# A change to a kernel

A Trainium2 kernel in Tile. Each change is traced through the code before it is run; then its result is given, and at the end why.

## The inputs

From the reference program:

~~~python
D_MODEL = 1024
BATCH = 1
SEQ = 1024
DEPTH = 1
MLA_HEADS = 8
QK_NOPE = 64
QK_ROPE = 32
V_DIM = 64
Q_LORA = 384
KV_LORA = 256
ROPE_BASE = 10000.0
Q_BLOCK = 128
MLA_OUT = MLA_HEADS * V_DIM
RWKV_HEADS = 8
RWKV_HEAD = 64
RWKV_DIM = RWKV_HEADS * RWKV_HEAD
DECAY_LORA = 64
AAA_LORA = 64
GATE_LORA = 128
LNX_EPS = 64e-5
N_DIR = 2
N_BRANCH = 2
MLA_IN = Q_LORA + KV_LORA + QK_ROPE
RWKV_IN = 3 * RWKV_DIM + N_DIR * DECAY_LORA + N_DIR * AAA_LORA + GATE_LORA
GATE_IN = N_BRANCH * D_MODEL
IN_DIM = MLA_IN + RWKV_IN + GATE_IN
N_GROUPS = 4
EXPERTS_PER_GROUP = 8
N_EXPERTS = N_GROUPS * EXPERTS_PER_GROUP
TOP_K = 2
D_EXPERT = 256
MOE_BLOCK = 128
NORM_EPS = 1e-6
DEPTH_2 = 2
N_MIXERS = 2
HEAD_DIM = 64
N_Q_HEADS = D_MODEL // HEAD_DIM
N_KV_HEADS = N_Q_HEADS // 4
GQA_GROUP = N_Q_HEADS // N_KV_HEADS
WINDOW = 128
BLOCK = 128
ROT_DIM = HEAD_DIM // 4
ROPE_THETA = 500000.0
LRU_WIDTH = D_MODEL
LRU_BLOCKS = 4
LRU_BLOCK_W = LRU_WIDTH // LRU_BLOCKS
CONV_WIDTH = 4
def setup_inputs(seed=0):
    out = dict(first_inputs(seed))
    for name, value in second_inputs(seed + 1).items():
        if name != "x":
            out[name + "_2"] = value
    return out
def setup_inputs(seed=0):
    import zlib
    import numpy as np
    out = dict(_drawn_inputs(seed))
    spreads = {}
    factors = {'q_norm_g': 8.0,
     'kv_norm_g': 8.0,
     'k_k': 62.824,
     'lnx_g': 29.592,
     'lnx_b': 29.685,
     'gate_b': 8.0,
     'router_group_b': 23.763,
     'router_expert_b': 27.484,
     'attn_sink_2': 64.0,
     'lru_b_rgate_2': 56.771,
     'lru_b_igate_2': 33.373,
     'w_up': 3.797,
     'a0': 4.512,
     'k_a': 6.872,
     'r_k': 3.189,
     'norm_ffn_g': 6.366}
    for name, (base, spread) in spreads.items():
        noise = np.random.default_rng([zlib.crc32(name.encode()), seed]).standard_normal(out[name].shape)
        drawn = base * np.exp(spread * noise) if base else spread * noise
        out[name] = __import__('jax').numpy.asarray(drawn.astype(out[name].dtype))
    for name, factor in factors.items():
        out[name] = (out[name] * factor).astype(out[name].dtype)
    return out
~~~

## The kernel

This version passes the check below. Parts that the changes do not touch are left out, as marked.

~~~python
from contextlib import ExitStack
import numpy as np
import concourse.bass as bass
import concourse.tile as tile
from concourse import mybir
F32 = mybir.dt.float32
F32R = mybir.dt.float32r
BF16 = mybir.dt.bfloat16
I32 = mybir.dt.int32
AF = mybir.ActivationFunctionType
OP = mybir.AluOpType
AX = mybir.AxisListType
T = 1024
D = 1024
KD = D // 128
NPAIR = 4
CH = 64
# ... lines 18 to 72 left out
def _vectors(i):
    cols, o = [], 0
    def add(name, a):
# ... lines 76 to 79 left out
        cols.append(a)
# ... lines 81 to 92 left out
def arrays(i):
# ... lines 94 to 101 left out
    order = list(range(1536, 1920))
    for p in range(4):
        for s in range(3):
            order += [512 * s + 128 * p + c for c in range(128)]
    idx = [RW0 + c for c in order] + list(range(640))
# ... lines 107 to 121 left out
    for h in range(8):
        n, r, w = wq[:, h, :64], wq[:, h, 64:], wq[:, h, sw]
        hq.append(np.concatenate([r, w, n] if h % 2 else [n, r, w], 1))
# ... lines 125 to 164 left out
    a["w13"] = _chunks(np.concatenate([i["w1"][0], i["w3"][0]], 2))
    a["w2"] = np.ascontiguousarray(i["w2"][0].reshape(32, 2, 128, 1024).transpose(0, 2, 1, 3)).reshape(32, 128, 2048)
    return a
class Prog:
    def __init__(self, tc, A):
        self.tc, self.nc, self.A = tc, tc.nc, A
    def consts(self, pool, temp):
        nc = self.nc
        tiles = []
        for p, n in ((temp, "cstb"), (pool, "cst")):
            t = p.tile([128, self.A[n].shape[1]], F32, name=n)
            nc.sync.dma_start(t, self.A[n])
            tiles.append(t)
# ... lines 178 to 214 left out
    def v(self, name, j=None):
        o, n = VOFF[name]
        if j is None:
            return self.vec[:, o:o + n]
        return self.vec[:, o + j:o + j + 1]
    def split(self, hi, lo, src):
        return self.nc.scalar.activation(hi, src, AF.Copy), self.nc.vector.tensor_sub(lo, src, hi.bitcast(F32))
# ... lines 222 to 233 left out
    def mm3(self, ps, lh, ll, rh, rl, first, last):
        t = self.nc.tensor
        t.matmul(ps, lh, rh, start=first, stop=False)
        t.matmul(ps, lh, rl, start=False, stop=False)
        t.matmul(ps, ll, rh, start=False, stop=last)
    def order(self, later, first):
        self.tc.add_manual_dep(later.ins, first.ins.name, mybir.DependencyInfo(
            mybir.DependencyClass.NoSync, mybir.DependencyReason.DATA), reason="one accumulation at a time")
# ... lines 242 to 264 left out
def s1(P, hpool, wpool, psum, dbg=None):
    nc, A = P.nc, P.A
# ... lines 267 to 281 left out
def z_tile(P, spool, psum, hT, m, use):
    nc = P.nc
    hh, hl = hT
    raw = spool.tile([128, KD, 128], F32, name="w_raw", bufs=1)
    nc.sync.dma_start(raw, P.A["w_in"][m].rearrange("p (k c) -> p k c", c=128))
    wh = spool.tile([128, KD, 128], F32R, name="w_hi")
    wl = spool.tile([128, KD, 128], F32R, name="w_lo")
    P.split(wh, wl, raw)
# ... lines 290 to 295 left out
def phase_a(P, zpool, spool, psum, hT, after=lambda j: None):
# ... lines 297 to 310 left out
    for m in range(37):
# ... lines 312 to 323 left out
        elif m < 20:
# ... lines 325 to 337 left out
            src = pt[:, 0:16].rearrange("p (b o) -> p b o", o=2)[:, :, 0]
            if j in (0, 3):
                nc.vector.tensor_copy(P.sms[:, w], src)
            else:
                nc.vector.tensor_add(P.sms[:, w], P.sms[:, w], src)
# ... lines 343 to 367 left out
class Rwkv:
    def __init__(self, P, pool, big, tmp, pc):
        self.P, self.pool, self.big, self.tmp, self.pc = P, pool, big, tmp, pc
# ... lines 371 to 379 left out
    def own(self, dram, pool, psw):
# ... lines 381 to 387 left out
        for b in range(4):
            t = pool.tile([128, NH, 128], F32, name=f"bd{b}", bufs=1)
            self.P.nc.gpsimd.memset(t, 0.0)
            self.bd.append(t)
    def ps(self, u=None):
        if not isinstance(u, int):
            return (self.pc if u is None else u).tile([128, 2, 512], F32, name="pc")[:, 0]
# ... lines 395 to 400 left out
    def load(self, name, src, g):
        t = self.t(name)
        self.P.nc.sync.dma_start(t, src[:, HT * g:HT * g + HT])
        return t
# ... lines 405 to 407 left out
    def stats(self, src, scale, u=None):
        P, nc, ps = self.P, self.P.nc, self.ps(u)
        for b in range(4):
            nc.tensor.matmul(ps[:, 2 * b:2 * b + 2], src[:, 128 * b:128 * b + 128], P.c("h2"), start=True, stop=True)
# ... lines 412 to 415 left out
        P, nc, ps = self.P, self.P.nc, self.ps(u)
# ... lines 417 to 422 left out
    def keys(self, p, g):
        P, nc, tmp = self.P, self.P.nc, self.tmp
        k = self.load("k", P.zr[3 * p + 1], g)
# ... lines 426 to 435 left out
        P, nc, ps = self.P, self.P.nc, self.ps(0)
# ... lines 437 to 455 left out
    def gram(self, lb, AR, da, mask, dr):
        P, nc = self.P, self.P.nc
        for g in range(2):
# ... lines 459 to 464 left out
            if mask is None:
# ... lines 466 to 469 left out
    def prep(self, p, d, g):
        P, nc, pool, tmp = self.P, self.P.nc, self.pp, self.pp
# ... lines 472 to 492 left out
        W = self.t("t0")
        nc.scalar.activation(W, cum, AF.Exp, scale=-CDEC)
# ... lines 495 to 497 left out
        k = self.load("k", P.zr[3 * p + 1], tg)
        kn = self.load("nkk", P.kn[p], tg)
# ... lines 500 to 505 left out
        r = self.load("r", P.zr[3 * p], tg)
# ... lines 507 to 521 left out
        v = self.load("v", P.zr[3 * p + 2], tg)
# ... lines 523 to 537 left out
    def inverse(self, p):
        P, nc, pool = self.P, self.P.nc, self.pp
# ... lines 540 to 546 left out
        at = lambda u, h, b: slice(32 * u + 16 * h + 8 * b, 32 * u + 16 * h + 8 * b + 8)
        for u in units:
            for h, b in part:
                nc.sync.dma_start(Ld[at(u, h, b)], L[u, rows(h, b), :, 32 * b:32 * b + 32].rearrange("j c t -> c j t"))
# ... lines 551 to 562 left out
        for u in units:
# ... lines 564 to 569 left out
            for x, t in ((0, Xn), (1, XT)):
                for h, b in part:
                    nc.sync.dma_start(t[rows(h, b), :, 32 * b:32 * b + 32], E[at(u, h, b), x].rearrange("c i j -> i c j"))
# ... lines 573 to 584 left out
    def finish(self, p, g, u=None):
        P, nc, tmp = self.P, self.P.nc, self.tmp
        y, y1 = self.load("y0", P.yd[p], g), self.load("y1", P.yd[4 + p], 1 - g)
# ... lines 588 to 600 left out
        ks, k1 = self.load("kds", P.kd[2 * p], g), self.load("kd1", P.kd[2 * p + 1], 1 - g)
        nc.vector.tensor_add(ks, ks, k1[:, ::-1])
        bo = self.load("r", P.zr[3 * p], g)
        v = self.load("v", P.zr[3 * p + 2], g)
        sg = self.load("sgd", P.sgd, g)
# ... lines 606 to 616 left out
def rwkv_chain(P, pool, psum, p):
# ... lines 618 to 621 left out
    def mm(ps, terms):
        last = [None, None]
        n = len(terms(0))
        for x in range(n):
            for u in U2:
                l, r = terms(u)[x]
                for h in range(2):
                    i = nc.tensor.matmul(ps[h2[h], h, 64 * u:64 * u + 64], l[h2[h]], r[h2[h]],
                                         start=(x == 0 and u == 0), stop=(x == n - 1), skip_group_check=True)
                    if last[h] is not None:
                        P.order(i, last[h])
# ... lines 633 to 636 left out
    for c in range(NCH):
# ... lines 638 to 642 left out
        A, Rr = (R[:, :, 128 * o + CH * m:128 * o + CH * m + CH] for m in range(2))
# ... lines 644 to 646 left out
        if S is not None:
# ... lines 648 to 652 left out
        mm(ps, lambda u: ([(A[:, u], S[:, u])] if S is not None else []) + [(LA[:, u], VT[:, u])])
# ... lines 654 to 658 left out
        if c < NCH - 1:
# ... lines 660 to 662 left out
            for h in range(2):
                src = ps[h2[h], h, 0:128].rearrange("p (u t) -> p u t", t=CH)
                if S is None:
                    nc.vector.tensor_copy(Sn[h2[h]], src)
                else:
                    nc.vector.tensor_add(Sn[h2[h]], src, SW[h2[h]])
        ps = pst()
        mm(ps, lambda u: ([(S[:, u], Rr[:, u])] if S is not None else []) + [(VT[:, u], MK[:, u]), (Ut[:, u], MB[:, u])])
# ... lines 671 to 676 left out
def mla(P, dram, pool, psum):
    nc, A = P.nc, P.A
    P.om = [dram.tile([128, T], F32, name=f"om{j}") for j in range(4)]
# ... lines 680 to 707 left out
    def keys(pr):
# ... lines 709 to 722 left out
        for g in range(2):
            ps = psum.tile([128, 4, 128], F32, name="pj", tag="pj")
            for b in range(4):
                bs = slice(128 * (4 * g + b), 128 * (4 * g + b) + 128)
                for k in range(2):
                    i = nc.tensor.matmul(ps[:, b], zk[:, k, bs], wv[:, k], start=(k == 0), stop=(k == 1))
                    if k == 0 and b:
                        P.order(i, last)
# ... lines 731 to 747 left out
    for h in range(8):
# ... lines 749 to 761 left out
            bs = slice(128 * (b % 4), 128 * (b % 4) + 128)
            S = psum.tile([128, 512], F32, name="S", bufs=MS)
            P.mm3(S, qh[:, bs], ql[:, bs], kh[:, s], kl[:, s], True, True)
            nc.vector.reduce_max(m[:, b, q:q + 1], S, axis=AX.X)
            nm = pool.tile([128, 1], F32, name="nm", bufs=4)
            nc.vector.tensor_scalar(nm, m[:, b, q:q + 1], -sc, None, op0=OP.mult)
            p = pool.tile([128, 512], F32, name="p", bufs=3)
            nc.scalar.activation(p, S, AF.Exp, bias=nm, scale=sc, accum_out=rs[:, b, q:q + 1])
            return p
        def flip(p, q):
            pp = psum.tile([128, 4, 128], F32, name="pt", bufs=MT)
            for k in range(4):
                nc.tensor.transpose(pp[:, k], p[:, 128 * k:128 * k + 128], P.c("ident"))
            pt = pool.tile([128, 4, 128], F32, name="pts", bufs=2)
            if q:
                nc.scalar.activation(pt, pp, AF.Copy)
            else:
                nc.vector.tensor_copy(pt, pp)
            return pt
        po = None
        def values(b, q, pt):
            nonlocal po, last
            if q == 0:
                po = psum.tile([128, 2, 64], F32, name="po", tag="pj")
            for k in range(4):
                i = nc.tensor.matmul(po[:, q], pt[:, k], V[:, 4 * q + k, 64 * par:64 * par + 64],
                                     start=(k == 0), stop=(k == 3))
                if q and k == 0:
                    P.order(i, last)
                last = i
            if q:
                nc.vector.tensor_copy(O2[:, b], po)
        last = None
        qq = [None]
        todo = [(b, q) for b in range(8) for q in range(2)]
        ps_, pts = {}, {}
        for n in range(len(todo) + 2):
            if n < len(todo):
                ps_[n] = score(*todo[n])
            if 0 <= n - 1 < len(todo):
                pts[n - 1] = flip(ps_.pop(n - 1), todo[n - 1][1])
            if n >= 2:
                values(*todo[n - 2], pts.pop(n - 2))
            if n == 4:
                nq = queries(h, 1)
            if n == 12 and h < 7:
                if par:
                    Vn = keys(pr + 1)
                nq = queries(h + 1, 0)
        mm = pool.tile([128, 8, 1], F32, name="mm", bufs=2)
        nc.vector.tensor_max(mm[:, :, 0], m[:, :, 0], m[:, :, 1])
        nc.vector.tensor_sub(m, m, mm.to_broadcast([128, 8, 2]))
        nc.scalar.activation(m, m, AF.Exp, scale=sc)
        nc.vector.tensor_mul(rs, rs, m)
        nc.vector.tensor_add(mm[:, :, 0], rs[:, :, 0], rs[:, :, 1])
        nc.vector.reciprocal(mm, mm)
        nc.vector.tensor_mul(m, m, mm.to_broadcast([128, 8, 2]))
        nc.vector.tensor_mul(O2, O2, m[:, :, :, None].to_broadcast([128, 8, 2, 64]))
        nc.vector.tensor_add(O[:, :, 64 * par:64 * par + 64], O2[:, :, 0], O2[:, :, 1])
        if par:
            for g in range(2):
                pp = psum.tile([128, 4, 128], F32, name="pj", tag="pj")
                for k in range(4):
                    nc.tensor.transpose(pp[:, k], O[:, 4 * g + k], P.c("ident"))
                ot = pool.tile([128, 512], F32, name="ot", bufs=1)
                nc.scalar.activation(ot, pp.rearrange("p a t -> p (a t)"), AF.Copy)
# ... lines 828 to 847 stand in the diff
        return tuple(t.rearrange("p (n c) -> p n c", n=n) for t in (hi, lo))
    def hold(self, free, n, act, dve):
        self.late = [()] * free + [(act, dve)] * n
def branch_out(P, W, pools, pb, psum, src, done):
    nc, A = P.nc, P.A
    opool, gpool, pool = pools
    for q in range(2):
        s = slice(512 * q, 512 * q + 512)
        oh = opool.tile([128, 8, 512], F32R, name="oh")
        ol = opool.tile([128, 8, 512], F32R, name="ol")
        for j in range(8):
            o = opool.tile([128, 512], F32, name="oraw", bufs=3)
            nc.sync.dma_start(o, src[j][:, s])
            P.split(oh[:, j], ol[:, j], o)
        mh = pool.tile([128, 8, 512], F32R, name="mh")
        ml = pool.tile([128, 8, 512], F32R, name="ml")
        for m2 in range(4):
            wh, wl = W(A["w_br"][m2], 16)
            for i in range(2):
                m = 2 * m2 + i
                p2 = []
                for br in range(2):
                    ps = pb.tile([128, 512], F32, name=f"br{br}", bufs=1 + br)
                    for k in range(4):
                        kk, x = 4 * br + k, 8 * i + 4 * br + k
                        P.mm3(ps, wh[:, x], wl[:, x], oh[:, kk], ol[:, kk], k == 0, k == 3)
                    p2.append(ps)
                t = []
                for br in range(2):
                    g = gpool.tile([128, 512], F32, name="gate", bufs=6)
                    nc.sync.dma_start(g, P.gt[8 * br + m][:, s])
                    nc.vector.scalar_tensor_tensor(g, g, 1.0, p2[br], op0=OP.add, op1=OP.mult)
                    t.append(g)
                nc.vector.tensor_add(t[0], t[0], t[1])
                nc.scalar.activation(mh[:, m], t[0], AF.Copy, scale=0.5)
                nc.vector.scalar_tensor_tensor(ml[:, m], t[0], 0.5, mh[:, m].bitcast(F32), op0=OP.mult,
                                               op1=OP.subtract)
        xs = []
        for n in range(2):
            w = [W(A["w_out"][2 * n + h], 4) for h in range(2)]
            for b in range(4):
                if n == 0:
                    x = pool.tile([128, D], F32, name="x1", bufs=5)
                    nc.sync.dma_start(x, A["x"][4 * q + b])
                    xs.append(x)
                bs = slice(128 * b, 128 * b + 128)
                ps = psum.tile([128, 512], F32, name="wo", bufs=2)
                for k in range(8):
                    wh, wl = w[k // 4]
                    P.mm3(ps, mh[:, k, bs], ml[:, k, bs], wh[:, k % 4], wl[:, k % 4], k == 0, k == 7)
                x = xs[b][:, 512 * n:512 * n + 512]
                nc.vector.tensor_add(x, x, ps)
                if n == 1:
                    done(4 * q + b, xs[b])
def row_scale(P, pool, x, g, bufs=2):
    nc = P.nc
    ss = pool.tile([128, 1], F32, name="n_ss", bufs=4)
    rs = pool.tile([128, 1], F32, name="n_rs", bufs=4)
    out = pool.tile([128, D], F32, name="n_out", bufs=bufs)
    nc.scalar.activation(out, x, AF.Square, accum_out=ss)
    nc.vector.tensor_scalar(ss, ss, 1.0 / D, 1e-6, op0=OP.mult, op1=OP.add)
    P.rsqrt1(pool, rs, ss)
    nc.vector.scalar_tensor_tensor(out, x, rs, g, op0=OP.mult, op1=OP.mult)
    return out
def transpose_rows(P, psum, x, dst):
    for g in range(2):
# ... lines 914 to 917 left out
class Moe1:
    def __init__(self, P, dram, keep, pool, psum):
        nc, A = P.nc, P.A
        self.P, self.pool, self.psum = P, pool, psum
# ... lines 922 to 936 left out
        P, nc = self.P, self.P.nc
# ... lines 938 to 946 left out
    def first(self, x, m, n, name):
        nc, sm = self.P.nc, self.sm
        oh = sm.tile([128, 8, n], F32, name=name)
        io = self.P.c("iota32")[:, None, 0:n].to_broadcast([128, 8, n])
        bc = lambda a: a[:, :, None].to_broadcast([128, 8, n])
        ix = sm.tile([128, 8], F32, name=name + "_ix")
        nc.vector.tensor_tensor(oh, x, bc(m), op=OP.is_lt)
        nc.vector.scalar_tensor_tensor(oh, oh, 64.0, io, op0=OP.mult, op1=OP.add)
        nc.vector.tensor_reduce(ix, oh, axis=AX.X, op=OP.min)
        nc.vector.tensor_tensor(oh, io, bc(ix), op=OP.is_equal)
        return oh
    def route(self, sm):
        P, nc, self.sm = self.P, self.P.nc, sm
# ... lines 960 to 964 left out
        goh = self.first(lgg, gm, 4, "goh")
# ... lines 966 to 976 left out
        oh0 = self.first(sel, m0, 8, "oh0")
        nc.vector.scalar_tensor_tensor(sel, oh0, -1e30, sel, op0=OP.mult, op1=OP.add)
        nc.vector.reduce_max(m1, sel, axis=AX.X)
        oh1 = self.first(sel, m1, 8, "oh1")
# ... lines 981 to 1011 left out
        nc.vector.tensor_single_scalar(ci, ci, 7, op=OP.arith_shift_right)
        xb, end = sm.tile([128, 32], F32, name="xb"), sm.tile([128, 32], F32, name="xend")
        nc.vector.tensor_scalar(xb, ci, 0.0, None, op0=OP.max)
        nc.vector.tensor_tensor_scan(end, P.c("one32"), xb, 0.0, op0=OP.mult, op1=OP.add)
        le = sm.tile([128, 16, 32], F32, name="le")
        nc.vector.tensor_tensor(le, end[:, None, :].to_broadcast([128, 16, 32]),
                                P.c("iota32")[:, 0:16, None].to_broadcast([128, 16, 32]), op=OP.is_le)
        ov = self.keep.tile([128, 2, 16], F32, name="m_ov")
        nc.vector.reduce_sum(ov[:, 0], le, axis=AX.X)
        nc.vector.tensor_mul(le, le, xb[:, None, :].to_broadcast([128, 16, 32]))
        nc.vector.reduce_sum(ov[:, 1], le, axis=AX.X)
        nc.vector.tensor_sub(ov[:, 1], P.c("iota32")[:, 0:16], ov[:, 1])
        nc.vector.tensor_scalar(ov[:, 1], ov[:, 1], 128.0, 128.0, op0=OP.mult, op1=OP.add)
        nc.vector.tensor_scalar(ov[:, 0], ov[:, 0], 31.0, None, op0=OP.min)
        self.ov = ov
        self.oi = self.keep.tile([1, 8], I32, name="m_oi")
        nc.vector.tensor_copy(self.oi, end[0:1, 31:32].to_broadcast([1, 8]))
    def fetch(self, pm, a1):
        P, nc, pool = self.P, self.P.nc, self.pool
        oh = pool.tile([128, 8, 128], BF16, name="m_oh", bufs=2)
        nc.vector.tensor_tensor(oh, P.iota1[:, None, :].to_broadcast([128, 8, 128]),
                                pm[:, :, None].to_broadcast([128, 8, 128]), op=OP.is_equal)
        ps = self.psum.tile([128, 512], F32, name="mi", bufs=1)
        for b in range(8):
            nc.tensor.matmul(ps[:, 0:6], oh[:, b], a1(b), start=(b == 0), stop=(b == 7))
        e = pool.tile([128, 1], F32, name="m_e", bufs=4)
        nc.vector.tensor_scalar(e, ps[:, 0:1], 0.5, 4096.0, op0=OP.is_lt, op1=OP.mult)
        sums = pool.tile([128, 2], F32, name="m_sums", bufs=4)
        nc.vector.reduce_sum(sums, ps[:, 0:6].rearrange("p (a c) -> p a c", c=3), axis=AX.X)
        ix = pool.tile([128, 1], I32, name="m_ix", bufs=4)
        nc.vector.scalar_tensor_tensor(ix, e, -1.0, sums[:, 0:1], op0=OP.add, op1=OP.add)
        xg = pool.tile([128, D], F32, name="m_xg", bufs=2)
        nc.gpsimd.memset(xg, 0.0)
        nc.gpsimd.indirect_dma_start(out=xg, out_offset=None, in_=self.h2,
                                     in_offset=bass.IndirectOffsetOnAxis(ap=ix[:, :1], axis=0),
                                     bounds_check=T - 1, oob_is_err=False)
        return ix, sums[:, 1:2], split_rows(P, pool, self.psum, xg)
    def expert(self, e):
        return self.fetch(self.pb[:, :, e], lambda b: self.a1[:, b, e])
    def hidden(self, xt, w):
        P, nc, pool = self.P, self.P.nc, self.pool
        xh, xl = xt
        ps = self.psum.tile([128, 512], F32, name="g1", bufs=2)
        for k in range(8):
            wh, wl = w[k // 4]
            P.mm3(ps, xh[:, k], xl[:, k], wh[:, k % 4], wl[:, k % 4], k == 0, k == 7)
        hid = pool.tile([128, 256], F32, name="m_hid", bufs=2)
        nc.scalar.activation(hid, ps[:, 0:256], AF.Silu)
        nc.vector.tensor_mul(hid, hid, ps[:, 256:512])
        return hid
    def output(self, hid, w, ix, gate):
        P, nc, pool = self.P, self.P.nc, self.pool
        pt = self.psum.tile([128, 4, 128], F32, name="th", bufs=1)
        for k in range(2):
            nc.tensor.transpose(pt[:, k], hid[:, 128 * k:128 * k + 128], P.c("ident"))
        hh, hl = (pool.tile([128, 2, 128], F32R, name=n, bufs=2) for n in ("m_hh", "m_hl"))
        P.split(hh, hl, pt[:, 0:2])
        wh, wl = w
        y = pool.tile([128, D], F32, name="m_y", bufs=2)
        for n in range(2):
            ps = self.psum.tile([128, 512], F32, name="g2", bufs=2)
            for k in range(2):
                P.mm3(ps, hh[:, k], hl[:, k], wh[:, 2 * k + n], wl[:, 2 * k + n], k == 0, k == 1)
            nc.scalar.activation(y[:, 512 * n:512 * n + 512], ps, AF.Copy, scale=gate)
        nc.gpsimd.indirect_dma_start(out=self.x1, out_offset=bass.IndirectOffsetOnAxis(ap=ix[:, :1], axis=0),
                                     in_=y, in_offset=None, bounds_check=T - 1, oob_is_err=False,
# ... lines 1078 to 1097 stand in the diff
        ovd = dram.tile([128, 2, 16], F32, name="m_ovd")
        n = nc.values_load(self.oi[0:1, 0:1], min_val=0, max_val=15)
        with P.tc.For_i(0, n, 1) as j:
            nc.sync.dma_start(pmd, self.pm)
            nc.sync.dma_start(a1d, self.a1)
            nc.sync.dma_start(ovd, self.ov)
            o = pool.tile([128, 2], F32, name="o_ov", bufs=1)
            nc.sync.dma_start(o, ovd[:, 0:2, bass.ds(j, 1)].rearrange("p a o -> p (a o)"))
            oe = pool.tile([1, 8], I32, name="o_e", bufs=1)
            nc.vector.tensor_copy(oe, o[0:1, 0:1].to_broadcast([1, 8]))
            e = nc.values_load(oe[0:1, 0:1], min_val=0, max_val=31)
            pm = pool.tile([128, 8], F32, name="o_pm", bufs=1)
            nc.sync.dma_start(pm, pmd[:, :, bass.ds(e, 1)].rearrange("p b o -> p (b o)"))
            a1 = pool.tile([128, 8, 6], BF16, name="o_a1", bufs=1)
            nc.sync.dma_start(a1, a1d[:, :, bass.ds(e, 1)].rearrange("p b o c -> p b (o c)"))
            pb = pool.tile([128, 8], BF16, name="o_pb", bufs=1)
            nc.vector.tensor_scalar(pb, pm, o[:, 1:2], None, op0=OP.subtract)
            ix, gate, xt = self.fetch(pb, lambda b: a1[:, b])
            one = lambda a: a.rearrange("o p c -> (o p) c")
            w13 = A["w13"].rearrange("e j p c -> j e p c")
            w = [W(one(w13[i][bass.ds(e, 1)]), 4) for i in range(2)]
            hid = self.hidden(xt, w)
            self.output(hid, W(one(A["w2"][bass.ds(e, 1)]), 4), ix, gate)
    def combine(self, b):
        x = self.pool.tile([128, D], F32, name="m_x", bufs=6)
        self.P.nc.sync.dma_start(x, self.x1[128 * b:128 * b + 128])
        return x
def split_rows(P, pool, psum, x):
    xh, xl = (pool.tile([128, 8, 128], F32R, name=n, bufs=2) for n in ("xth", "xtl"))
    transpose_rows(P, psum, x, lambda g, ps: P.split(xh[:, 4 * g:4 * g + 4], xl[:, 4 * g:4 * g + 4], ps))
    return xh, xl
class Norm:
    def __init__(self, P, pool, keep, row):
        self.P, self.pool = P, pool
        self.g, self.b = (keep.tile([128, D], F32, name=f"ln_{n}") for n in "gb")
        for i, t in enumerate((self.g, self.b)):
            P.nc.sync.dma_start(t, P.A["rows"][row + i:row + i + 1].to_broadcast([128, D]))
    def __call__(self, x, out):
        P, nc, pool = self.P, self.P.nc, self.pool
        st = pool.tile([128, 2, 6], F32, name="ln_st", bufs=4)
        mv = pool.tile([128, 2], F32, name="ln_mv", bufs=4)
        for i in range(2):
            nc.vector.bn_stats(st[:, i], x[:, 512 * i:512 * i + 512])
        nc.vector.bn_aggr(mv, st)
        ve = pool.tile([128, 3], F32, name="ln_ve", bufs=4)
        nc.vector.tensor_scalar(ve[:, 0:1], mv[:, 1:2], 1e-5, None, op0=OP.add)
        P.rsqrt1(pool, ve[:, 1:2], ve[:, 0:1])
        nc.vector.scalar_tensor_tensor(ve[:, 2:3], mv[:, 0:1], -1.0, ve[:, 1:2], op0=OP.mult, op1=OP.mult)
        nc.scalar.activation(out, x, AF.Identity, scale=ve[:, 1:2], bias=ve[:, 2:3])
        nc.vector.tensor_mul(out, out, self.g)
        nc.vector.tensor_add(out, out, self.b)
def x_parts(pool):
    return tuple(pool.tile([128, 8, 8, 128], F32R, name=n) for n in ("xTh", "xTl"))
def attention(P, W, pool, psums, xT, xpool, qd):
    nc, A = P.nc, P.A
    pss, psum = psums
    xh, xl = xT
    tab = pool.tile([128, 8, 2, 16], F32, name="a_tab")
    nc.sync.dma_start(tab, A["rope2"])
    sink = pool.tile([128, 16], F32, name="a_sink")
    nc.sync.dma_start(sink, A["sink"].to_broadcast([128, 16]))
    nsink = pool.tile([128, 16], F32, name="a_nsink")
    nc.vector.tensor_scalar(nsink, sink, -1.0, None, op0=OP.mult)
    mask = pool.tile([128, 384], F32, name="a_mask")
    nc.sync.dma_start(mask, A["band"])
    kh, kl = (pool.tile([128, 4, T], F32R, name=n) for n in ("a_kh", "a_kl"))
# ... lines 1164 to 1203 left out
    class Unit:
# ... lines 1205 to 1238 left out
        def values(self, hd, pt):
# ... lines 1240 to 1242 left out
            for k, x in enumerate(self.kb):
                ins = nc.tensor.matmul(self.po[:, hd], pt[:, k], V[:, x, 64 * g:64 * g + 64], start=(k == 0),
                                       stop=(k == len(self.kb) - 1), skip_group_check=True)
                if self.last is not None:
                    P.order(ins, self.last)
# ... lines 1248 to 1261 left out
    for i in range(len(todo) + 5):
# ... lines 1263 to 1267 left out
        if 0 <= i - 1 < len(todo):
            b, n, hd = todo[i - 1]
            pts[i - 1] = unit[b, n].flip(hd, ps.pop(i - 1))
        if 0 <= i - 2 < len(todo):
            b, n, hd = todo[i - 2]
            unit[b, n].values(hd, pts.pop(i - 2))
        if 0 <= i - 5 < len(todo):
            b, n, hd = todo[i - 5]
            if hd == 7:
                unit.pop((b, n)).out()
    return oh, ol
def load_parts(P, xpool, pool, src):
    oh, ol = x_parts(xpool)
    for q in range(2):
        for j in range(8):
            o = pool.tile([128, 4, 128], F32, name="p_o", bufs=3)
            P.nc.sync.dma_start(o, src[j][:, 512 * q:512 * q + 512].rearrange("p (b t) -> p b t", t=128))
# ... lines 1285 to 1298 left out
    P.nc.vector.scalar_tensor_tensor(out, x, ALPHA, ps, op0=OP.mult, op1=OP.add)
class Moe2:
    def __init__(self, P, keep, pool, psum, layer, x, acc):
        nc, A = P.nc, P.A
        self.P, self.pool, self.psum, self.layer, self.x, self.acc = P, pool, psum, layer, x, acc
# ... lines 1304 to 1310 left out
        P, nc, pool = self.P, self.P.nc, self.pool
# ... lines 1312 to 1323 left out
        P, nc = self.P, self.P.nc
# ... lines 1325 to 1388 left out
        return act, nc.vector.scalar_tensor_tensor(self.pm, before(sel), 1.0, sel, op0=OP.add, op1=OP.mult)
    def fetch(self, e):
        P, nc, pool = self.P, self.P.nc, self.pool
# ... lines 1392 to 1397 left out
        ix = pool.tile([128, 1], I32, name="e_ix", bufs=4)
        sums = pool.tile([128, 2], F32, name="e_sums", bufs=4)
        nc.vector.reduce_sum(sums, ps[:, 0:6].rearrange("p (a c) -> p a c", c=3), axis=AX.X)
        nc.vector.tensor_copy(ix, sums[:, 0:1])
        xg = pool.tile([128, D], F32, name="e_xg", bufs=2)
        nc.gpsimd.indirect_dma_start(out=xg, out_offset=None, in_=self.x,
                                     in_offset=bass.IndirectOffsetOnAxis(ap=ix[:, :1], axis=0))
        return ix, sums[:, 1:2], split_rows(P, pool, self.psum, xg)
    def hidden(self, xt, wsrc, W, h):
        P, nc, pool = self.P, self.P.nc, self.pool
        xh, xl = xt
        pp = []
        for part in range(2):
# ... lines 1411 to 1416 left out
            pp.append(ps)
        hid = pool.tile([128, 512], F32, name="e_hid", bufs=2)
        nc.scalar.activation(hid, pp[0], AF.Silu)
        nc.vector.tensor_mul(hid, hid, pp[1])
        return hid
    def flip(self, hid):
        P, nc, pool = self.P, self.P.nc, self.pool
        pt = self.psum.tile([128, 4, 128], F32, name="tr", bufs=2)
        for k in range(4):
            nc.tensor.transpose(pt[:, k], hid[:, 128 * k:128 * k + 128], P.c("ident"))
# ... lines 1427 to 1429 left out
    def output(self, hT, wsrc, W, ix, gate):
        P, nc, pool = self.P, self.P.nc, self.pool
        y = pool.tile([128, D], F32, name="e_y", bufs=2)
        for n in range(2):
            ps = self.psum.tile([128, 512], F32, name="g2", bufs=2)
            for q in range(2):
                wh, wl = W(wsrc[2 * n + q], 4)
                hh, hl = hT[q]
                for k in range(4):
                    P.mm3(ps, hh[:, k], hl[:, k], wh[:, k], wl[:, k], q + k == 0, q + k == 4)
            nc.scalar.activation(y[:, 512 * n:512 * n + 512], ps, AF.Copy, scale=gate)
        nc.gpsimd.indirect_dma_start(out=self.acc, out_offset=bass.IndirectOffsetOnAxis(ap=ix[:, :1], axis=0),
                                     in_=y, in_offset=None, compute_op=OP.add)
    def experts(self, W):
        gu, dn = self.P.A["w_gu"][self.layer], self.P.A["w_dn"][self.layer]
        nxt = self.fetch(0)
        for e in range(16):
            ix, gate, xt = nxt
# ... lines 1448 to 1452 left out
            self.output(hT, dn[e], W, ix, gate)
def lru(P, W, pool, psz, psg, xT, ho):
    nc, A = P.nc, P.A
# ... lines 1456 to 1489 left out
    for n in range(4):
        w = W(A["lru_in"][2 * n], 16)
        xc, ch, cl = [], [], []
        for i in range(2):
# ... lines 1494 to 1506 left out
            xc.append(c)
            ch.append(h)
            cl.append(l)
        wg = W(A["lru_g"][n], 16)
        wi = W(A["lru_in"][2 * n + 1], 16)
        for i in range(2):
            m = 2 * n + i
            gate = []
            av, uv, qv = [], [], []
            for d in range(2):
                v = 8 * d + m
                act = []
                for g in range(2):
                    ps = psg.tile([128, 2, 512], F32, name="lg", bufs=2)
                    for k in range(2):
                        x = ((d * 2 + g) * 2 + k) * 2 + i
                        for q in range(2):
                            s = slice(512 * q, 512 * q + 512)
                            P.mm3(ps[:, q], wg[0][:, x], wg[1][:, x], ch[k][:, s], cl[k][:, s], k == 0, k == 1)
                    o = new("l_ri", 3)
                    nc.scalar.activation(o, ps.rearrange("p q t -> p (q t)"), AF.Tanh,
                                         bias=hb[:, 16 * g + v:16 * g + v + 1], scale=0.5)
                    act.append(o)
                r, ig = act
                a = new("l_a", 2)
                nc.scalar.activation(a, r, AF.Exp, scale=ns[:, v:v + 1], bias=ns[:, v:v + 1])
                nc.scalar.activation(r, r, AF.Tanh, scale=sp[:, v:v + 1], bias=sp[:, v:v + 1])
                a2 = new("l_a2", 2)
                nc.scalar.activation(a2, a, AF.Square)
                nc.vector.scalar_tensor_tensor(a2, a2, 1.0, r, op0=OP.add, op1=OP.mult)
                nc.vector.scalar_tensor_tensor(ig, ig, 1.0, xc[i], op0=OP.add, op1=OP.mult)
                av.append(a)
                qv.append(a2)
                uv.append(ig)
            for d in range(2):
                nc.scalar.activation(qv[d], qv[d], AF.Sqrt)
                e = 0 if d == 0 else T - 1
                nc.vector.memset(qv[d][:, e:e + 1], 1.0)
                nc.vector.scalar_tensor_tensor(uv[d], uv[d], 0.5, qv[d], op0=OP.mult, op1=OP.mult)
                rv = (lambda x: x) if d == 0 else (lambda x: x[:, ::-1])
                nc.vector.tensor_tensor_scan(rv(qv[d]), rv(av[d]), rv(uv[d]), 0.0, op0=OP.mult, op1=OP.add)
            nc.vector.tensor_add(qv[0], qv[0], qv[1])
            ge = new("l_ge", 2)
            nc.scalar.activation(ge, project(wi, i), AF.Gelu_apprx_tanh)
            nc.vector.tensor_mul(qv[0], qv[0], ge)
            nc.sync.dma_start(ho[m], qv[0])
def program(nc, tc, A, out):
    P = Prog(tc, A)
    PS, DR = bass.MemoryType.PSUM, bass.MemoryType.DRAM
    def pools(es):
        return lambda name, bufs=1, **k: es.enter_context(
            tc.tile_pool(name=name, bufs=bufs, reuse_waits="tile", **k))
    with ExitStack() as es:
        pool = pools(es)
        dram = es.enter_context(tc.tile_pool(name="dram", bufs=1, space=DR))
        cp = pool("const")
        orw = [dram.tile([128, T], F32, name=f"orw{j}") for j in range(4)]
        with ExitStack() as e:
            P.consts(cp, pools(e)("constb", side="right"))
            branches(P, dram, orw)
        W = Stream(P, pool("raw", 2), pool("parts", 3))
        with ExitStack() as e:
            p = pools(e)
            mk = p("m1keep")
            with ExitStack() as e2:
                p2 = pools(e2)
                s4, pb, ps = [p2(f"s4{x}") for x in "ogx"], p2("psb", space=PS), p2("ps4", space=PS)
                M = Moe1(P, dram, mk, p2("m1rows"), ps)
# ... lines 1575 to 1581 stand in the diff
                W.less()
            xs = [dram.tile([T, D], F32, name=f"xs{l}") for l in range(2)]
            ao = [dram.tile([128, T], F32, name=f"ao{j}") for j in range(8)]
            xe = ExitStack()
            xp = pools(xe)("xT", side="right")
            xT = x_parts(xp)
            with ExitStack() as e2:
                p2 = pools(e2)
                M.pool, ps = p2("m1c", side="right"), p2("psc", space=PS, side="right")
                nc.sync.dma_start(M.g, A["rows"][1:2].to_broadcast([128, D]))
                for b in range(8):
                    x = row_scale(P, M.pool, M.combine(b), M.g, 4)
                    to_columns(P, ps, x, xT, b, xs[0])
        for layer in range(2):
            src = xs[layer]
            w_o = A["lru_out" if layer else "w_o"]
            xm, acc, yd = (dram.tile([T, D], F32, name=f"{n}{layer}") for n in ("xm", "acc", "yd"))
            rows = lambda t, b: t[128 * b:128 * b + 128]
            with ExitStack() as e:
                p = pools(e)
                if layer == 0:
                    qd = dram.tile([16, 128, 2, 4, 128], F32, name="qd")
                    ap, psq = p("att"), p("psq", space=PS, side="right")
                    o = attention(P, W, ap, (p("pss", space=PS), p("psa", space=PS)), xT, xp, qd)
                    def spill(n, b, ps):
                        s = slice(512 * n, 512 * n + 512)
                        x = ap.tile([128, 512], F32, name="p_xh", bufs=2)
                        nc.sync.dma_start(x, rows(src, b)[:, s])
                        residual(P, x, x, ps)
                        nc.sync.dma_start(rows(yd, b)[:, s], x)
                    project_out(P, W, o, psq, 0, w_o, spill)
                else:
                    lru(P, W, p("lru"), p("psz", space=PS), p("psg", space=PS), xT, ao)
            with ExitStack() as e:
                p = pools(e)
                M = Moe2(P, p("m2keep"), None, None, layer, xm, acc)
                with ExitStack() as e2:
                    p2 = pools(e2)
                    M.pool, M.psum = p2("m2rows"), p2("psr", space=PS)
                    norm = Norm(P, M.pool, M.pool, 2 + 4 * layer)
                    ys = {}
                    def done(b):
                        x = M.pool.tile([128, D], F32, name="ln_o", bufs=2)
                        norm(ys.pop(b), x)
                        M.rows(b, x)
                    def direct(n, b, ps):
                        s = slice(512 * n, 512 * n + 512)
                        if n == 0:
                            ys[b] = M.pool.tile([128, D], F32, name="p_x", bufs=5)
                            nc.sync.dma_start(ys[b], rows(src, b))
                        residual(P, ys[b][:, s], ys[b][:, s], ps)
                        if n:
                            done(b)
                    if layer == 0:
                        for b in range(4):
                            ys[b] = M.pool.tile([128, D], F32, name="p_x", bufs=5)
                            nc.sync.dma_start(ys[b], rows(yd, b))
                            done(b)
                    else:
                        o = load_parts(P, xp, M.pool, ao)
                        project_out(P, W, o, M.psum, 0, w_o, direct)
                    project_out(P, W, o, M.psum, 1, w_o, direct)
# ... lines 1644 to 1650 stand in the diff
                    M.pool, M.psum = p2("m2"), p2("psm2", space=PS)
                    M.experts(W)
                    W.less()
                with ExitStack() as e2:
                    p2 = pools(e2)
                    if layer == 0:
                        xe = ExitStack()
                        xp = pools(xe)("xT", side="right")
                        xT = x_parts(xp)
                    fp, ps = p2("m2f", side="right"), p2("psf", space=PS, side="right")
                    norm = Norm(P, fp, fp, 4 + 4 * layer)
                    for b in range(8):
                        y, x = (fp.tile([128, D], F32, name=n, bufs=4) for n in ("f_y", "f_x"))
                        nc.sync.dma_start(y, acc[128 * b:128 * b + 128])
                        norm(y, x)
                        if layer == 0:
                            to_columns(P, ps, x, xT, b, xs[1])
                        else:
                            nc.sync.dma_start(out[b], x)
def to_columns(P, psum, x, xT, b, rows):
    P.nc.sync.dma_start(rows[128 * b:128 * b + 128], x)
    transpose_rows(P, psum, x, lambda g, ps: P.split(xT[0][:, b, 4 * g:4 * g + 4], xT[1][:, b, 4 * g:4 * g + 4], ps))
def branches(P, dram, orw):
    nc, tc = P.nc, P.tc
    PS = bass.MemoryType.PSUM
    def pools(e):
        return lambda name, bufs=1, **k: e.enter_context(
            tc.tile_pool(name=name, bufs=bufs, reuse_waits="tile", **k))
    with ExitStack() as e:
        right = pools(e)
        p = lambda name, bufs=1, **k: right(name, bufs, side="right", **k)
        P.keep(p("keep"), dram)
        ch, pc = p("ch"), p("pc", space=PS)
        R = Rwkv(P, p("rp"), p("big"), p("tmp", 1), pc)
        def after(m):
            if m in (5, 8, 11, 14):
                j = (m - 5) // 3
                for g in range(2):
                    R.keys(j, g)
                if j:
                    pair(j - 1)
            if m == 16:
                pair(3)
                R.inverse(3)
                finish(0, 0)
                own.close()
                R.big, pc3 = p("fin"), p("pc3", space=PS)
                rwkv_chain(P, p("ch3"), pc3, 3)
                finish(1)
                finish(2)
                finish(3, pc3)
        def pair(j):
            for g in range(2):
                for d in range(2):
                    R.prep(j, d, g)
                    if (g, d) == (0, 0) and j:
                        R.inverse(j - 1)
                        rwkv_chain(P, ch, pc, j - 1)
        def finish(j, u=None):
            for g in range(2):
                nc.sync.dma_start(orw[j][:, HT * g:HT * g + HT], R.finish(j, g, u))
        own = ExitStack()
        po = pools(own)
        R.own(dram, po("prep", side="right"), [po(f"pw{i}", n, space=PS, side="right") for i, n in enumerate(PW)])
        with ExitStack() as e2:
            p2 = pools(e2)
            zps, hp = p2("zps", 2, space=PS), p2("hp")
            with tc.tile_pool(name="s1p", bufs=1) as sp1:
                hT = s1(P, hp, sp1, zps)
            phase_a(P, p2("zp", 2), p2("sp", 2), zps, hT, after)
        with ExitStack() as e2:
            p2 = pools(e2)
            mla(P, dram, p2("ml"), p2("m1", space=PS))
def kernel(**inputs):
# ... lines 1725 to 1728 left out
    A = {k[3:]: nc.dram_tensor(k, v.shape, mybir.dt.from_np(v.dtype), kind="ExternalInput").ap()
# ... lines 1730 to 1735 left out
~~~

## The check

Each version is built for the chip and then run in the instruction-level simulator with its race detector on. The run must end, and the outputs must be finite and agree with the reference within bounds. A version can fail by a data race, a semaphore race, a deadlock, NaN or inf, wrong values, a read of memory that it has not written, or a refusal by the build. The simulator fills memory that was never written with NaN and refuses most reads of bytes that still belong to an earlier tile. Tile gives a tile its slot at its first write; tiles of one tag take their slots in the order in which the code first writes them, while other ready work may be reordered; a deadlock over slots is found when the kernel is built.

## Change 1, to the kernel above

~~~diff
--- before.py
+++ after.py
@@ -828,20 +828,22 @@
                 nc.sync.dma_start(P.om[pr][:, 512 * g:512 * g + 512], ot)
 class Stream:
     def __init__(self, P, raw, parts):
-        self.P, self.raw, self.parts, self.n, self.late = P, [raw], [parts], 0, []
-    def more(self, raw, parts):
-        self.raw.append(raw)
-        self.parts.append(parts)
+        self.P, self.pools, self.parts, self.n, self.late = P, [raw, raw], parts, 0, []
+    def more(self, raw, n):
+        self.pools += [raw] * n
+        self.n = 2
     def less(self):
-        self.raw.pop()
-        self.parts.pop()
-    def __call__(self, src, n):
-        i = self.n % len(self.raw)
+        self.pools = self.pools[0:2]
+    def load(self, src):
+        raw = self.pools[self.n % len(self.pools)].tile([128, 2048], F32, name="wraw")
         self.n += 1
-        raw = self.raw[i].tile([128, 2048], F32, name="wraw")
         self.P.nc.sync.dma_start(raw, src)
-        hi = self.parts[i].tile([128, 2048], F32R, name="whi")
-        lo = self.parts[i].tile([128, 2048], F32R, name="wlo")
+        return raw
+    def __call__(self, src, n, raw=None):
+        if raw is None:
+            raw = self.load(src)
+        hi = self.parts.tile([128, 2048], F32R, name="whi")
+        lo = self.parts.tile([128, 2048], F32R, name="wlo")
         parts = self.P.split(hi, lo, raw)
         for i, first in zip(parts, self.late.pop(0) if self.late else ()):
             self.P.order(i, first)
@@ -1078,20 +1080,25 @@
                                      compute_op=OP.add)
     def experts(self, W, dram):
         A = self.P.A
-        first = lambda e: [W(A["w13"][e, j], 4) for j in range(2)]
-        w, f, h = first(0), {0: self.expert(0)}, {}
+        f, h = {0: self.expert(0)}, {}
+        order = [("w13", 0, 0), ("w13", 0, 1)]
+        for e in range(1, 4):
+            order += [("w13", e, 0), ("w13", e, 1), ("w2", e - 1, None)]
+        at = lambda n, e, j: A[n][e] if j is None else A[n][e, j]
+        early = {o: W.load(at(*o)) for o in order[0:7]}
+        get = lambda *o: W(at(*o), 4, early.pop(o, None))
+        first = lambda e: [get("w13", e, j) for j in range(2)]
         self.overflow(W, dram)
         for e in range(33):
             if e < 32:
-                if e:
-                    w = first(e)
+                w = first(e)
                 if e < 31:
                     f[e + 1] = self.expert(e + 1)
                 ix, gate, xt = f.pop(e)
                 h[e] = (self.hidden(xt, w), ix, gate)
             if e:
                 hid, ix, gate = h.pop(e - 1)
-                self.output(hid, W(A["w2"][e - 1], 4), ix, gate)
+                self.output(hid, get("w2", e - 1, None), ix, gate)
     def overflow(self, W, dram):
         P, nc, pool, A = self.P, self.P.nc, self.pool, self.P.A
         pmd, a1d = dram.tile([128, 8, 32], F32, name="m_pmd"), dram.tile([128, 8, 32, 6], BF16, name="m_a1d")
@@ -1575,7 +1582,7 @@
                 branch_out(P, W, s4, pb, ps, P.om + orw, M.rows)
             with ExitStack() as e2:
                 p2 = pools(e2)
-                W.more(p2("raw2", 2), p2("parts2", 3))
+                W.more(p2("raw2", 8), 8)
                 M.pool, M.psum = p2("m1"), p2("psm1", space=PS)
                 M.route(p2("m1sm"))
                 M.experts(W, dram)
@@ -1644,7 +1651,7 @@
                     xe.close()
                     xe = ExitStack()
                     xw = pools(xe)
-                    W.more(xw("raw2", 2, side="right"), xw("parts2", 3, side="right"))
+                    W.more(xw("raw2", 8, side="right"), 8)
                     W.hold(2, 8, *M.select(p2("m2sm")))
                 with xe, ExitStack() as e2:
                     p2 = pools(e2)
~~~

### Trace

1. Hunks in order.
 - `Stream`: `self.raw` and `self.parts` stop being lists. `self.pools` is a list with one entry per slot, `[raw, raw]`, and there is a single `parts` pool. `more(raw, n)` appends n entries and sets `self.n = 2`; `less` cuts the list back to two. `load` allocates tag "wraw" and issues the DMA; `__call__` loads if no tile is given, then splits into "whi"/"wlo".
 - `Moe1.experts`: seven loads are issued ahead of `overflow`; `first(0)` moves from before `overflow` to after it.
 - `program`, twice: `raw2` goes from 2 to 8 buffers and `parts2` disappears.

2. Space. A raw tile is 2048 × 4 = 8192 bytes per partition. Old extra: raw2 2 × 8192 = 16384, parts2 3 × 2 × 8192 = 49152, in total 65536. New extra: 8 × 8192 = 65536. The sum is byte-for-byte the same on the same side at both call sites, so SBUF use does not grow.

3. Names and shapes. `order` has 2 + 3·3 = 11 entries. `order[0:7]` is w13(0,0), w13(0,1), w13(1,0), w13(1,1), w2(0), w13(2,0), w13(2,1). `at` gives `A["w13"][e, j]` or `A["w2"][e]`, the same sources as before; `a["w2"]` ends in `.reshape(32, 128, 2048)`, matching the tile. `get("w2", e - 1, None)` forms the key ("w2", e-1, None), identical to the key in `early`, and `get("w13", e, j)` likewise. Could an early tile be used with the wrong expert? Each key carries both indices, and `pop` removes it once, so no.

4. Slot walk in Moe1. `more` sets n = 2 with ten entries: indices 0,1 raw and 2..9 raw2. Early loads take n = 2..8, which is seven tiles in raw2, one slot left. `overflow` is traced once and calls `W` three times: n = 9 is raw2's eighth slot, n = 10 and 11 are the two raw slots. Does the body need a slot that is freed only after the loop, which would be a deadlock? The seven held tiles are all in raw2, and the body asks raw2 for exactly one slot. Its two raw slots were last held by `branch_out` tiles, whose splits are earlier code. The body can run.

5. The parts pool around the loop. Before the change, `first(0)` left parts tiles live across `overflow`. Now nothing from parts is live there: `expert(0)` uses m_oh, m_xg, xth, xtl only. The body takes three pairs, w[0], w[1] and the w2 pair, against 3 buffers. All three fit even if none is freed within the iteration, and the earlier tenants are `branch_out` weights whose matmuls precede the loop.

6. xth/xtl have 2 buffers: one held by `expert(0)` through the loop, one used by the body's `fetch`. The `f` dictionary is filled at the same place relative to the loop as before. m_ix has 4, m_sums 4; the count there is unaffected.

7. After the loop, first trips. e = 0: `first(0)` splits early tiles 1 and 2 into two parts pairs; `expert(1)`; `hidden` reads both pairs. e = 1: `first(1)` splits tiles 3 and 4, the second of which reuses the pair that `hidden(0)` read, a read earlier in code. Then `output(0)` splits tile 5, w2(0). e = 2: tiles 6 and 7, then w2(1) is not in `early`, so `load` runs with n = 12, index 2, raw2's ninth tile. By then all seven early tiles have had their splits written in code. So no new tile waits on a reader that comes later.

8. Middle and last trips. From e = 3 each trip loads w13, w13, w2 at n = 13, 14, 15; n = 12..19 fill raw2 eight times and 20, 21 use raw. Ten successive tiles meet ten distinct slots, with each load directly followed by its split in code. Parts: two pairs read by `hidden(e)`, one by `output(e-1)`, then the next trip. Three live pairs at most, against 3. At e = 32 only w2(31) is fetched. No index passes 31.

9. Do the prefetched bytes get clobbered during the dynamic loop, or read before landing? The seven tiles are unreleased until their splits, `self.P.split(hi, lo, raw)`, so their slots cannot be handed out. The split reads the tile that `dma_start(raw, src)` wrote, a tracked dependency. The Trainium skill's DMA page says a DMA has landed only once the full semaphore increment arrives, and these waits are generated from that dependency, across the loop as for other pre-loop tiles.

10. In Moe1 raw2's memory formerly belonged to `branch_out` pools, in Moe2 to the `xT` pool. The pool is opened with `reuse_waits="tile"`, which places waits on those tiles. Both sites open it after the corresponding `with` or `xe.close()`, as raw2/parts2 did.

11. `less`. `self.pools[0:2]` leaves `[raw, raw]`; n is left at some value, but both entries are the same pool, so `n % 2` picks raw whatever it is. No reference to a closed pool remains, and a second `more` in layer 1 starts from two entries again. `W.more` without a `parts` argument: both printed call sites pass the new form.

12. Moe2. `hold(2, 8, ...)` counts `W` calls, which pop one entry of `late` each; `load` does not pop, so Moe2's count is the same. Moe1 runs with `late` empty. The ordered splits come after select's instructions in code, so the edges point forward. Raw tiles: eight in raw2, then two in raw. `output` uses one parts pair at a time. Lines 1411 to 1416 of `hidden`, which hold the other `W` calls, are left out; how many pairs they keep live is not shown, and three are available.

13. Operands. The split still reads a [128, 2048] F32 SBUF tile on ScalarE and VectorE, and the DMA stays on the sync queue from DRAM to SBUF. No engine meets a new memory. PSUM tags are not touched.

14. Weighing: the riskiest new access is the set of seven raw tiles held across `For_i`. It is closed by `order[0:7]` with `self.n = 2`: seven plus one body tile equals raw2's eight, with the other two in raw. The second risk is dropping from six parts pairs to three; the printed uses need at most three, with only Moe2's hidden lines unseen. No fault was found, so the forecast is a pass.

Verdict before the run: it passes the check (chance of passing: 88 in 100).

### Result

The version passed the check.

## Why change 1 passed

A near version deadlocked:

~~~text
DeadlockException: Deadlock detected!
Tile wraw_15454 (needed by I-15455, InstDMACopy from kernel.py::840) is waiting for a slot of tag 'wraw' (without tag= or offset=, a tile's tag is its name) of pool 'raw' (bufs=2); all of that tag's slots are held by wraw_15115, wraw_15121.
Tile whi_14867 (needed by I-14788, BassTileLoopBlock from kernel.py::1098) is waiting for a slot of tag 'whi' (without tag= or offset=, a tile's tag is its name) of pool 'parts' (bufs=3); only 2 of that tag's slots are held (by whi_14723, whi_14729), but this control-flow block can't start until as many are free as its body uses.
[cut]
~~~

From that version to this one:

~~~diff
--- before.py
+++ after.py
@@ -835,8 +835,12 @@
     def less(self):
         self.pools = self.pools[0:2]
-    def __call__(self, src, n):
+    def load(self, src):
         raw = self.pools[self.n % len(self.pools)].tile([128, 2048], F32, name="wraw")
         self.n += 1
         self.P.nc.sync.dma_start(raw, src)
+        return raw
+    def __call__(self, src, n, raw=None):
+        if raw is None:
+            raw = self.load(src)
         hi = self.parts.tile([128, 2048], F32R, name="whi")
         lo = self.parts.tile([128, 2048], F32R, name="wlo")
@@ -1077,11 +1081,16 @@
     def experts(self, W, dram):
         A = self.P.A
-        first = lambda e: [W(A["w13"][e, j], 4) for j in range(2)]
-        w, f, h = first(0), {0: self.expert(0)}, {}
+        f, h = {0: self.expert(0)}, {}
+        order = [("w13", 0, 0), ("w13", 0, 1)]
+        for e in range(1, 4):
+            order += [("w13", e, 0), ("w13", e, 1), ("w2", e - 1, None)]
+        at = lambda n, e, j: A[n][e] if j is None else A[n][e, j]
+        early = {o: W.load(at(*o)) for o in order[0:7]}
+        get = lambda *o: W(at(*o), 4, early.pop(o, None))
+        first = lambda e: [get("w13", e, j) for j in range(2)]
         self.overflow(W, dram)
         for e in range(33):
             if e < 32:
-                if e:
-                    w = first(e)
+                w = first(e)
                 if e < 31:
                     f[e + 1] = self.expert(e + 1)
@@ -1090,5 +1099,5 @@
             if e:
                 hid, ix, gate = h.pop(e - 1)
-                self.output(hid, W(A["w2"][e - 1], 4), ix, gate)
+                self.output(hid, get("w2", e - 1, None), ix, gate)
     def overflow(self, W, dram):
         P, nc, pool, A = self.P, self.P.nc, self.pool, self.P.A
~~~

The place most likely to break is slot use around the `For_i` in `overflow`. Its body calls `W` three times, twice for `w13` and once for `w2`, so it asks for three `whi` and three `wlo` tiles. `parts` has three buffers and is now the only pool for them.

The deciding rule comes from the message: a control-flow block "can't start until as many are free as its body uses". In the near version `w, f, h = first(0), {0: self.expert(0)}, {}` split two weights before `self.overflow(W, dram)`. The holders `whi_14723` and `whi_14729` are likely those two. Their readers, in `hidden(0)`, are written after the loop, so I-14788 found one slot free of three. The `wraw_15454` wait is likely a consequence.

Here, of the weight work, only `W.load(at(*o))` runs before the loop, and `w = first(e)` comes after it, so no `parts` tile is held there. The seven early tiles lie in `raw2`, which has eight slots. The body takes the eighth, then the two of `raw`.

The kernel before change 1 also ran `first(0)` early. There `i = self.n % len(self.raw)` spread it over `parts` and `parts2`: one tile held and two free in each, while the body took at most two from either.

On a chip. No chip run of this version is shown, and a pass in the simulator leaves that open.

The trace in hindsight. The "only" in step 5 leaves out `m_e`, `m_sums` and `m_ix`, which `expert(0)` also uses, but none of them is a `parts` tile. Step 5 decided it: no `parts` tile is live across `overflow`, and the body's three pairs fit three buffers. Step 4's count recounts correctly: loads n = 2 to 8 hold seven `raw2` slots, and the body takes n = 9, 10 and 11. The near run confirms that the loop needs its slots free at its start, which step 5 met with its "even if none is freed". Step 12 left open how many pairs the omitted lines of `hidden` in `Moe2` keep live; the pass settles that three buffers suffice there for the build. Steps 9 and 10 rest on Tile's generated waits, and the passing run showed no race.

To carry over. When a change merges tile pools or moves allocations around a `For_i`, count for each tag with tiles still held when the loop starts those tiles plus the ones that its body first writes, against that tag's `bufs`. Prefetch into a tag whose spare slots cover the body.
